# A change to a kernel

A Trainium2 kernel in Tile for eight cores. Each change is traced through the code before it is run; then its result is given, and at the end why.

## The inputs

From the reference program:

~~~python
D_MODEL = 1024
BATCH = 1
SEQ = 512
DEPTH = 1
HEAD_DIM = 64
N_HEADS_MOBA = 8
N_HEADS_SB = 8
WIDTH_MOBA = N_HEADS_MOBA * HEAD_DIM
WIDTH_SB = N_HEADS_SB * HEAD_DIM
MOBA_BLOCK = 256
MOBA_TOPK = 3
MOBA_Q_CHUNK = 16
SB_Q_BLOCK = 128
REL_BUCKETS = 32
REL_MAX_DIST = 128
NORM_EPS = 1e-6
NEG_INF = -1e30
PROJ_SPLITS = [WIDTH_MOBA] * 4 + [WIDTH_SB] * 4 + [D_MODEL] * 2
IN_WIDTH = sum(PROJ_SPLITS)
SPLIT_POINTS = [int(c) for c in np.cumsum(PROJ_SPLITS)[:-1]]
kernel_name = "hybrid_moba_stickbreaking_block"
_drawn_inputs = setup_float32
def setup_float32(seed: int = 0) -> dict:
    key = jax.random.key(0)
    ks = jax.random.split(key, 10)
    f32 = jnp.float32
    x = jax.random.normal(ks[0], (BATCH, SEQ, D_MODEL), f32)
    norm_w = 1.0 + 0.02 * jax.random.normal(ks[1], (DEPTH, D_MODEL), f32)
    w_in = jax.random.normal(ks[2], (DEPTH, D_MODEL, IN_WIDTH), f32) * D_MODEL ** -0.5
    merge_gate_b = 0.01 * jax.random.normal(ks[3], (DEPTH, 2 * D_MODEL), f32)
    q_norm_w = 1.0 + 0.02 * jax.random.normal(ks[4], (DEPTH, HEAD_DIM), f32)
    k_norm_w = 1.0 + 0.02 * jax.random.normal(ks[5], (DEPTH, HEAD_DIM), f32)
    rel_bias = 0.2 * jax.random.normal(ks[6], (N_HEADS_MOBA, REL_BUCKETS), f32)
    w_up_moba = jax.random.normal(ks[7], (DEPTH, WIDTH_MOBA, D_MODEL), f32) * WIDTH_MOBA ** -0.5
    w_up_sb = jax.random.normal(ks[8], (DEPTH, WIDTH_SB, D_MODEL), f32) * WIDTH_SB ** -0.5
    w_out = jax.random.normal(ks[9], (DEPTH, D_MODEL, D_MODEL), f32) * D_MODEL ** -0.5
    return {"x": x, "norm_w": norm_w, "w_in": w_in, "merge_gate_b": merge_gate_b,
            "q_norm_w": q_norm_w, "k_norm_w": k_norm_w, "rel_bias": rel_bias,
            "w_up_moba": w_up_moba, "w_up_sb": w_up_sb, "w_out": w_out}
def setup_float32(seed=0):
    import zlib
    import numpy as np
    out = dict(_drawn_inputs(seed))
    spreads = {}
    factors = {'norm_w': 7.659,
     'merge_gate_b': 42.633,
     'q_norm_w': 8.0,
     'k_norm_w': 8.0,
     'rel_bias': 6.823}
    for name, (base, spread) in spreads.items():
        noise = np.random.default_rng([zlib.crc32(name.encode()), seed]).standard_normal(out[name].shape)
        drawn = base * np.exp(spread * noise) if base else spread * noise
        out[name] = __import__('jax').numpy.asarray(drawn.astype(out[name].dtype))
    for name, factor in factors.items():
        out[name] = (out[name] * factor).astype(out[name].dtype)
    return out
def setup_inputs():
    return {k: jnp.asarray(v).astype(jnp.bfloat16) for k, v in setup_float32(0).items()}
~~~

## The kernel

This version passes the check below.

~~~python
import math
import ml_dtypes
import numpy as np
import concourse.bass as bass
from concourse import mybir
from concourse.libnrt import PhysicalAddress, get_dma_mask_from_physical, logical_to_physical_core_id
BF = mybir.dt.bfloat16
F32 = mybir.dt.float32
F32R = mybir.dt.float32r
A = mybir.AluOpType
AF = mybir.ActivationFunctionType
AX = mybir.AxisListType
NEG = -1e30
EPS = 1e-6
GROUPS = [list(range(8))]
NW = 384
def input_shard_spec():
    return {"rel_bias": (("core_a", "core_b", "hbm"), None)}
def _bucket(n):
    if n < 16:
        return max(n, 0)
    v = 16 + int(np.float32(np.log(np.float32(n) / np.float32(16.0))) / np.float32(math.log(8.0)) * np.float32(16))
    return min(v, 31)
def _onehot():
    oh = np.zeros((33, NW), np.float32)
    for m in range(NW):
        dist = 255 - m
        oh[32 if dist < 0 else _bucket(dist), m] = 1.0
    oh[31] -= 1.0
    return oh.astype(ml_dtypes.bfloat16)
def kernel(tc, ins, outs):
    nc = tc.nc
    V, S, G, T = nc.vector, nc.scalar, nc.gpsimd, nc.tensor
    nc.scalar.preload_act_table_set("natural_log_exp_and_others")
    oh_dram = nc.inline_tensor(_onehot(), name="onehot_buckets")
    with (
        tc.sbuf_pool(name="sb", bufs=1) as sb,
        tc.psum_pool(name="ps", bufs=8) as pp,
        tc.tile_pool(name="dr", bufs=1, space=bass.MemoryType.DRAM) as dr,
    ):
        def ps(name, dt=F32, n=512):
            return pp.tile([128, n], dt, name=name, tag="b")
        def st(shape, dt, name):
            return sb.tile(shape, dt, name=name)
        x0 = ins["x"][0]
        nw8 = st([8, 128], BF, "nw8")
        rbc = st([32, 1], BF, "rbc")
        qkn = st([128, 1], BF, "qkn")
        rb = st([33, 1], BF, "rb")
        xT = st([128, 8, 512], BF, "xT")
        wqk, wv, wz = (st([128, 8, 2, 64], BF, n) for n in ("wqk", "wv", "wz"))
        wqkb = st([128, 8, 128], BF, "wqkb")
        wg = st([128, 8, 256], BF, "wg")
        oh = st([33, NW], BF, "oh")
        gsm = st([128, 2], BF, "gsm")
        row = st([1, NW], F32R, "row")
        xmy = st([128, 4, 128], BF, "xmy")
        wup = st([128, 8, 1024], BF, "wup")
        wout = [st([128, 8, 256], BF, f"wout{c}") for c in range(4)]
        hT = st([128, 256], F32R, "hT")
        win = ins["w_in"][0].rearrange("(t p) (s c) -> p t s c", p=128, c=512)
        wing = ins["w_in"][0].rearrange("(t p) (s c) -> p t s c", p=128, c=1024)
        ident = st([128, 128], BF, "ident")
        warm = st([128, 512], BF, "warm")
        ones = st([128, 128], BF, "ones")
        blkr = st([128, 128], F32R, "blkr")
        epsr = st([128, 128], F32R, "epsr")
        flip = st([128, 128], F32R, "flip")
        smask = st([128, 256], BF, "smask")
        nincl = st([128, 128], F32R, "nincl")
        nones = st([128, 128], F32R, "nones")
        qm, km, qs, ks = (st([128, 512], F32R, n) for n in ("qm", "km", "qs", "ks"))
        vv = st([128, 4, 128], BF, "vv")
        xr = st([128, 8, 512], F32R, "xr")
        xsq = st([128, 8, 512], BF, "xsq")
        wqkr = st([128, 8, 128], F32R, "wqkr")
        xb = st([128, 8, 512], BF, "xb")
        xh = st([128, 8, 512], BF, "xh")
        nwf = st([128, 8], F32, "nwf")
        og = [st([128, 8, 256], BF, f"og{c}") for c in range(2)]
        qknf = st([128, 1], F32, "qknf")
        nwb = st([128, 8], BF, "nwb")
        R = st([128, 512], F32, "R")
        mcol = st([128, 4], F32R, "mcol")
        identr = st([128, 128], F32R, "identr")
        rcol = st([128, 4], F32, "rcol")
        sq = st([128, 512], F32R, "sq")
        rq = st([128, 512], F32, "rq")
        HS = [slice(0, 256), slice(256, 512)]
        QT = [slice(i * 128, (i + 1) * 128) for i in range(4)]
        def scale_w(eng, dst, src, k0, k1):
            n = dst.shape[2]
            eng.tensor_tensor(dst[:, k0:k1, :], src[:, k0:k1].rearrange("p t g c -> p t (g c)"),
                              nwb[:, k0:k1].unsqueeze(2).broadcast_to([128, k1 - k0, n]), op=A.mult)
        E = mybir.EngineType
        with tc.manual_schedule(engines={E.SP, E.PE, E.DVE, E.Activation, E.Pool}):
            nc.sync.dma_start_transpose(out=xT[:, 0:4, :], in_=x0[:, 0:512])
            nc.sync.dma_start_transpose(out=xT[:, 4:6, :], in_=x0[:, 512:768])
            nc.sync.dma_start_transpose(out=xT[:, 6:8, :], in_=x0[:, 768:1024])
            pid = nc.sync.partition_id()
            rbd = ins["rel_bias"][:, :]
            def load_w(eng, p, w, s0, s1):
                for g, s in enumerate((s0, s1)):
                    eng.dma_start(out=w[:, :, g] if len(w.shape) == 4 else w[:, :, g * 64:(g + 1) * 64],
                                  in_=win[:, :, s, bass.ds(p * 64, 64)])
            gpid = nc.gpsimd.partition_id()
            apid = nc.scalar.partition_id()
            def load_g(eng, p, w, g, s, ks):
                eng.dma_start(out=w[:, ks, g], in_=win[:, ks, s, bass.ds(p * 64, 64)])
            load_g(G, gpid, wqk, 0, 0, slice(0, 4))
            load_g(S, apid, wqk, 1, 1, slice(0, 4))
            S.dma_start(out=nw8[:], in_=ins["norm_w"][0].rearrange("(t p) -> t p", p=128))
            S.dma_start(out=rbc[0:32, :], in_=rbd.rearrange("o r -> r o"))
            load_g(G, gpid, wqk, 0, 0, slice(4, 8))
            load_g(S, apid, wqk, 1, 1, slice(4, 8))
            V.memset(warm[:], 0.0)
            S.dma_start(out=oh[:], in_=oh_dram[:, :])
            nc.sync.dma_start(out=qkn[0:64, :], in_=ins["q_norm_w"].rearrange("o r -> r o"))
            nc.sync.dma_start(out=qkn[64:128, :], in_=ins["k_norm_w"].rearrange("o r -> r o"))
            load_w(nc.sync, pid, wv, 2, 6)
            load_w(nc.sync, pid, wz, 3, 7)
            G.memset(ident[:], 0.0)
            G.affine_select(out=ident[:], in_=ident[:], compare_op=A.not_equal, fill=1.0, base=0,
                            pattern=[[-1, 128]], channel_multiplier=1)
            load_w(G, gpid, wqkb, 4, 5)
            V.memset(rb[:], NEG)
            V.memset(ones[:], 1.0)
            V.memset(blkr[:].bitcast(F32), 0.0)
            V.memset(blkr[0:64, 0:64].bitcast(F32), 1.0 / 64)
            V.memset(blkr[64:128, 64:128].bitcast(F32), 1.0 / 64)
            V.memset(nones[:].bitcast(F32), -1.0)
            V.memset(smask[:], 0.0)
            V.tensor_copy(identr[:], ident[:])
            V.tensor_scalar(epsr[:], ident[:], EPS, None, op0=A.mult)
            def mk_xb(k):
                V.tensor_scalar(xb[:, k, :], xT[:, k, :], nwf[:, k:k + 1], None, op0=A.mult)
            p_w = ps("p_w")
            def warmup(n, w=512):
                for _ in range(n):
                    T.matmul(p_w[:, 0:w], lhsT=warm[:, 0:128], rhs=warm[:, 0:w], start=True, stop=True)
            warmup(72, 64)
            p_s = pp.tile([128, 8], BF, name="p_s", tag="b")
            T.transpose(p_s[:], nw8[:], ident[0:8, 0:8])
            V.tensor_copy(xr[:, 0, :], xT[:, 0, :])
            V.tensor_copy(xr[:, 1, :], xT[:, 1, :])
            V.tensor_copy(nwb[:], p_s[:])
            V.tensor_copy(nwf[:], p_s[:])
            V.tensor_scalar(rb[0:32, :], rbc[0:32, :], 8.0, None, op0=A.mult)
            G.tensor_copy(xr[:, 2, :], xT[:, 2, :])
            warmup(2)
            def bias_row2():
                rd = row[:].bitcast(F32)
                nc.sync.dma_start(out=hT[:].bitcast(F32), in_=bass.AP(rd.tensor, rd.offset, [list(rd.ap[0]), [1, 128], [1, 256]]))
            wov = ins["w_out"][0].rearrange("(t p) d -> p t d", p=128)
            def load_out(c, t0=0, t1=8):
                nc.sync.dma_start(out=wout[c][:, t0:t1, :], in_=wov[:, t0:t1, c * 256:(c + 1) * 256])
            def late_loads():
                bias_row2()
                for g in range(2):
                    nc.sync.dma_start(out=wg[:, :, g * 128:(g + 1) * 128],
                                      in_=wing[:, :, 4 + g, bass.ds(pid * 128, 128)])
                for h in range(2):
                    nc.sync.dma_start(out=xmy[h * 64:(h + 1) * 64],
                                      in_=x0[bass.ds(pid * 64, 64), :].rearrange("p (c h f) -> p c h f", h=2, f=128)[:, :, h])
                nc.sync.dma_start(out=wup[0:64], in_=ins["w_up_moba"][0].rearrange("(h p) d -> p h d", p=64))
                nc.sync.dma_start(out=wup[64:128], in_=ins["w_up_sb"][0].rearrange("(h p) d -> p h d", p=64))
                load_out(0)
                load_out(1)
            p_qk, p_sc = ps("p_qk"), ps("p_sc")
            def mm(p, w, rhs, k, lo=0):
                T.matmul(p[:], lhsT=w[:, k, lo:lo + 128], rhs=rhs[:, k, :], start=(k == 0), stop=(k == 7))
            def mm_sc(k):
                if k == 0:
                    T.matmul(p_sc[:, 0:4], lhsT=warm[:, 0:128], rhs=warm[:, 0:4], start=True, stop=False)
                for t in range(4):
                    T.matmul(p_sc[:, t:t + 1], lhsT=xsq[:, k, QT[t]], rhs=ones[:, 0:1], start=False, stop=False)
                if k == 7:
                    T.matmul(p_sc[:, 0:4], lhsT=warm[:, 0:128], rhs=warm[:, 0:4], start=False, stop=True)
            for k in range(7):
                S.activation(xsq[:, k, :], xT[:, k, :], AF.Square)
            mm_sc(0)
            mm_sc(1)
            for k in range(0, 4, 2):
                scale_w(V, wqkr, wqk, k, k + 2)
            V.tensor_copy(xr[:, 3, :], xT[:, 3, :])
            V.tensor_copy(xr[:, 4, :], xT[:, 4, :])
            for g in range(2):
                V.tensor_tensor(wqkr[:, 4:8, g * 64:(g + 1) * 64], wqk[:, 4:8, g],
                                nwb[:, 4:8].unsqueeze(2).broadcast_to([128, 4, 64]), op=A.mult)
            V.tensor_copy(xr[:, 6, :], xT[:, 6, :])
            V.tensor_tensor(xsq[:, 7, :], xT[:, 7, :], xT[:, 7, :], op=A.mult)
            for k in (5, 7):
                G.tensor_copy(xr[:, k, :], xT[:, k, :])
            G.memset(flip[:].bitcast(F32), 0.0)
            G.affine_select(out=flip[:].bitcast(F32), in_=flip[:].bitcast(F32), compare_op=A.not_equal, fill=1.0, base=-127,
                            pattern=[[1, 128]], channel_multiplier=1)
            for c in range(2):
                m = smask[:, c * 128:(c + 1) * 128]
                G.affine_select(out=m, in_=m, compare_op=A.is_gt, fill=NEG, base=0,
                                pattern=[[1, 128]], channel_multiplier=-1)
            G.memset(nincl[:].bitcast(F32), -1.0)
            G.affine_select(out=nincl[:].bitcast(F32), in_=nincl[:].bitcast(F32), compare_op=A.is_ge, fill=0.0,
                            base=0, pattern=[[-1, 128]], channel_multiplier=1)
            mm(p_qk, wqkr, xr, 0)
            mm(p_qk, wqkr, xr, 1)
            mm_sc(2)
            mm(p_qk, wqkr, xr, 2)
            mm(p_qk, wqkr, xr, 3)
            mm_sc(3)
            mm_sc(4)
            p_r0 = ps("p_r0")
            T.matmul(p_r0[0:1, 0:NW], lhsT=rb[:], rhs=oh[:], start=True, stop=True)
            S.copy(row[:], p_r0[0:1, 0:NW])
            mm(p_qk, wqkr, xr, 4)
            mm(p_qk, wqkr, xr, 5)
            mm_sc(5)
            mm(p_qk, wqkr, xr, 6)
            mm_sc(6)
            mm_sc(7)
            mm(p_qk, wqkr, xr, 7)
            for k in range(3):
                mk_xb(k)
            V.tensor_scalar(mcol[:], p_sc[:, 0:4], 1.0 / 1024, EPS, op0=A.mult, op1=A.add)
            for h in range(2):
                S.activation(sq[:, HS[h]], p_qk[:, HS[h]], AF.Square)
            late_loads()
            for k in range(3, 8):
                mk_xb(k)
            V.tensor_copy(qknf[:], qkn[:])
            p_qkb = ps("p_qkb")
            mrow = [mcol[:, t:t + 1].broadcast_to([128, 128]) for t in range(4)]
            p_mse = ps("p_mse")
            p_ms = [ps("p_ms0"), ps("p_ms1")]
            for t in range(4):
                T.matmul(p_mse[:, QT[t]], lhsT=mrow[t], rhs=identr[:], start=True, stop=True)
            mm(p_qkb, wqkb, xb, 0)
            for h in range(2):
                T.matmul(p_ms[h][:, 0:256], lhsT=blkr[:], rhs=sq[:, HS[h]], start=True, stop=False)
                for t in range(2):
                    T.matmul(p_ms[h][:, QT[t]], lhsT=mrow[2 * h + t], rhs=epsr[:], start=False, stop=(t == 1))
            for k in range(1, 8):
                mm(p_qkb, wqkb, xb, k)
            S.activation(R[:], p_mse[:], AF.Ln)
            S.activation(rcol[:], mcol[:].bitcast(F32), AF.Ln)
            for h in range(2):
                S.activation(rq[:, HS[h]], p_ms[h][:, 0:256], AF.Ln)
            for h in range(2):
                S.activation(rq[:, HS[h]], rq[:, HS[h]], AF.Exp, scale=-0.5)
            S.activation(R[:], R[:], AF.Exp, scale=-0.5)
            S.activation(rcol[:], rcol[:], AF.Exp, scale=-0.5)
            S.preload_act_table_set("softplus")
            def q_moba(h):
                V.scalar_tensor_tensor(qm[0:64, HS[h]], in0=p_qk[0:64, HS[h]], scalar=qknf[0:64, :],
                                       in1=rq[0:64, HS[h]], op0=A.mult, op1=A.mult)
            def k_moba(h):
                V.scalar_tensor_tensor(km[0:64, HS[h]], in0=p_qk[64:128, HS[h]], scalar=qknf[64:128, :],
                                       in1=rq[64:128, HS[h]], op0=A.mult, op1=A.mult)
            q_moba(0)
            k_moba(0)
            q_moba(1)
            V.scalar_tensor_tensor(qs[64:128, :], in0=p_qkb[0:64, :], scalar=0.125, in1=R[0:64, :],
                                   op0=A.mult, op1=A.mult)
            V.tensor_tensor(ks[64:128, :], p_qkb[64:128, :], R[64:128, :], op=A.mult)
            k_moba(1)
            mgb = ins["merge_gate_b"].rearrange("o (g d) -> (o g) d", g=2)
            G.dma_start(out=gsm[:], in_=mgb[:, bass.ds(gpid * 128, 128)].rearrange("g p -> p g"))
            for k in range(8):
                G.tensor_tensor(xh[:, k, :], xb[:, k, :], R[:], op=A.mult)
            for c in range(2):
                G.memset(og[c][:], 0.0)
            p_v = ps("p_v")
            def mm_v(t):
                for k in range(8):
                    T.matmul(p_v[:, QT[t]], lhsT=xb[:, k, QT[t]], rhs=wv[:, k].rearrange("p g c -> p (g c)"),
                             start=(k == 0), stop=(k == 7))
            p_z = ps("p_z")
            def mm_z(k0, k1):
                for k in range(k0, k1):
                    T.matmul(p_z[:], lhsT=wz[:, k].rearrange("p g c -> p (g c)"), rhs=xb[:, k, :],
                             start=(k == 0), stop=(k == 7))
            mm_z(0, 7)
            sA, zB, zC, zA, sB, sC = (ps(n) for n in ("sA", "zB", "zC", "zA", "sB", "sC"))
            sreg = [sA[:, 0:128], sA[:, 128:384], sB[:, 0:384], sC[:, 0:512]]
            def zmm(out, t, c0, start):
                T.matmul(out, lhsT=ks[64:128, QT[t]], rhs=qs[64:128, c0:512], start=start, stop=False)
            def smm(i, start):
                T.matmul(sreg[i], lhsT=qm[0:64, QT[i]], rhs=km[0:64, 0:128 * (i + 1)], start=start, stop=False)
            def near(i, stop=True):
                n, w = 128 * (i + 1), 128 * min(i + 1, 2)
                T.matmul(sreg[i][:, n - w:n], lhsT=flip[:], rhs=hT[:, 256 - w:256], start=False, stop=stop)
            zmm(zB[:, 128:512], 1, 128, True)
            smm(1, True)
            smm(0, False)
            zmm(zB[:, 0:128], 3, 384, False)
            smm(2, True)
            zmm(zC[:, 0:256], 2, 256, True)
            smm(3, True)
            zmm(zA[:], 0, 0, True)
            T.matmul(zB[:, 0:256], lhsT=ident[:], rhs=smask[:, 0:256], start=False, stop=True)
            T.matmul(zC[:, 0:128], lhsT=ident[:], rhs=smask[:, 0:128], start=False, stop=True)
            T.matmul(zA[:, 0:128], lhsT=ident[:], rhs=smask[:, 0:128], start=False, stop=True)
            near(1, False)
            near(0)
            near(2)
            near(3)
            zreg = {"B": (zB[:, 0:512], slice(0, 512)), "C": (zC[:, 0:256], slice(512, 768)),
                    "A": (zA[:, 0:512], slice(768, 1280))}
            spos = {3: slice(0, 128), 1: slice(128, 512), 2: slice(512, 768), 0: slice(768, 1280)}
            sp = st([128, 1280], F32R, "sp")
            wT = st([128, 1280], BF, "wT")
            def suffix(b, later):
                for out, j in later:
                    T.matmul(out, lhsT=nones[:], rhs=sp[:, spos[j]], start=False, stop=False, skip_group_check=True)
                T.matmul(zreg[b][0], lhsT=nincl[:], rhs=sp[:, zreg[b][1]], start=False, stop=True,
                         skip_group_check=True)
            def weights(b):
                S.activation(wT[:, zreg[b][1]], zreg[b][0], AF.Exp)
            for b in "BCA":
                S.activation(sp[:, zreg[b][1]], zreg[b][0], AF.Softplus)
            S.preload_act_table_set("exp_and_others")
            zs = st([128, 512], F32, "zs")
            sg = st([128, 512], F32, "sg")
            sz = st([128, 512], F32, "sz")
            mx = st([128, 4], F32, "mx")
            den = st([128, 4], F32, "den")
            P = [st([128, 128 * (i + 1)], BF, f"P{i}") for i in range(4)]
            pT = st([128, 10, 128], BF, "pT")
            def rowmax(i):
                V.reduce_max(mx[:, i:i + 1], sreg[i], axis=AX.X)
                V.tensor_scalar(mx[:, i:i + 1], mx[:, i:i + 1], -0.125, None, op0=A.mult)
            mm_z(7, 8)
            for i in range(4):
                rowmax(i)
            for t in range(3):
                mm_v(t)
            suffix("C", [(zC[:, 128:256], 3)])
            suffix("B", [(zB[:, 384:512], 3), (zB[:, 256:512], 2)])
            suffix("A", [(zA[:, 384:512], 3), (zA[:, 256:512], 2), (zA[:, 128:512], 1)])
            for i in range(4):
                S.activation(P[i][:], sreg[i], AF.Exp, scale=0.125, bias=mx[:, i:i + 1], accum_out=den[:, i:i + 1])
            def norm(i):
                V.reciprocal(den[:, i:i + 1], den[:, i:i + 1])
                V.tensor_scalar(P[i][:], P[i][:], den[:, i:i + 1], None, op0=A.mult)
            norm(0)
            norm(1)
            V.tensor_tensor(zs[:], p_z[:], R[:], op=A.mult)
            norm(2)
            norm(3)
            off = (0, 1, 3, 6)
            PT = [pp.tile([128, 8, 128], BF, name=f"PT{c}", tag="b") for c in range(2)]
            def tr(i):
                for j in range(i + 1):
                    T.transpose(PT[i // 2][:, off[i] + j - (3 if i >= 2 else 0), :], P[i][:, QT[j]], ident[:])
            def evac(c):
                b0, n = ((0, 3), (3, 7))[c]
                V.tensor_copy(pT[:, b0:b0 + n, :], PT[c][:, 0:n, :])
            p_g = [ps("p_g0"), ps("p_g1")]
            gsrc = st([128, 2, 8, 64], BF, "gsrc")
            gbf = st([128, 2], F32, "gbf")
            def gate_logits(g, k0, k1):
                for k in range(k0, k1):
                    mm(p_g[g], wg, xh, k, g * 128)
            def gate_tanh(g):
                S.activation(gsrc[:, g].rearrange("p s f -> p (s f)"), p_g[g][:], AF.Tanh, scale=0.5,
                             bias=gbf[:, g:g + 1])
            V.tensor_scalar(gbf[:], gsm[:], 0.5, None, op0=A.mult)
            for b in "CBA":
                weights(b)
            tr(0)
            tr(1)
            mm_v(3)
            evac(0)
            V.tensor_tensor(vv[:], p_v[:].rearrange("p (t c) -> p t c", t=4),
                            rcol[:].unsqueeze(2).broadcast_to([128, 4, 128]), op=A.mult)
            gate_logits(0, 0, 1)
            tr(2)
            tr(3)
            evac(1)
            gate_logits(0, 1, 4)
            S.activation(sg[:], zs[:], AF.Tanh, scale=0.5)
            p_oab = ps("p_oab")
            ob = p_oab[64:128, :]
            T.matmul(ob[:, 128:512], lhsT=vv[:, 1, 64:128], rhs=wT[:, spos[1]], start=True, stop=False)
            T.matmul(ob[:, 256:512], lhsT=vv[:, 2, 64:128], rhs=wT[:, spos[2]], start=False, stop=False)
            T.matmul(ob[:, 384:512], lhsT=vv[:, 3, 64:128], rhs=wT[:, spos[3]], start=False, stop=False)
            T.matmul(ob[:, 128:512], lhsT=vv[:, 0, 64:128], rhs=wT[:, 896:1280], start=False, stop=True)
            T.matmul(ob[:, 0:128], lhsT=vv[:, 0, 64:128], rhs=wT[:, 768:896], start=True, stop=True)
            def pv(i):
                for j in range(i + 1):
                    T.matmul(p_oab[0:64, QT[i]], lhsT=vv[:, j, 0:64], rhs=pT[:, off[i] + j, :], start=(j == 0), stop=(j == i))
            for i in range(4):
                pv(i)
            V.scalar_tensor_tensor(sz[:], in0=sg[:], scalar=1.0, in1=zs[:], op0=A.add, op1=A.mult)
            osrc = st([128, 8, 64], BF, "osrc")
            V.scalar_tensor_tensor(osrc[:].rearrange("p s f -> p (s f)"), in0=p_oab[:], scalar=0.5, in1=sz[:],
                                   op0=A.mult, op1=A.mult)
            V.tensor_copy(wout[2][0:1, 0, 0:1], osrc[0:1, 0, 0:1])
            V.tensor_copy(wout[2][0:1, 4, 0:1], osrc[0:1, 0, 0:1])
            gate_logits(0, 4, 8)
            gate_tanh(0)
            gate_logits(1, 0, 8)
            gate_tanh(1)
            act = st([128, 8, 64], BF, "act")
            gate = st([128, 2, 8, 64], BF, "gate")
            with tc.collective(replica_groups=GROUPS, shared_outs=[act[:], gate[:]], sems=3) as cc:
                inc = cc.remote_dma_broadcast_einops(act[:], osrc[:], remote_sem=cc.sems[0],
                                                     rearrange="R p S f -> S p R f")
                ginc = [cc.remote_dma_broadcast_einops(gate[:, g], gsrc[:, g], remote_sem=cc.sems[1 + g],
                                                       rearrange="R p S f -> S p R f") for g in range(2)]
                cc.wait_inc(cc.sems[0], inc, acquire=[act[:]])
                for g in range(2):
                    cc.wait_inc(cc.sems[1 + g], ginc[g], acquire=[gate[:, g]])
            load_out(2, 0, 4)
            load_out(2, 4, 8)
            gs = st([128, 512], BF, "gs")
            base = st([128, 8, 64], BF, "base")
            late = st([128, 8, 64], BF, "late")
            y = st([128, 8, 64], BF, "y")
            gf = gate[:].rearrange("p g s f -> p g (s f)")
            basef, latef, yf = (t[:].rearrange("p s f -> p (s f)") for t in (base, late, y))
            ysb = [st([128, 512], BF, f"ysb{g}") for g in range(2)]
            for q in range(4):
                pair = [ps(f"p_ya{q}"), ps(f"p_yb{q}")]
                for d2 in range(2):
                    d = 2 * q + d2
                    for h in range(8):
                        for rows, p in ((slice(0, 64), pair[0]), (slice(64, 128), pair[1])):
                            T.matmul(p[:, d2 * 64:(d2 + 1) * 64], lhsT=wup[rows, h, d * 128:(d + 1) * 128],
                                     rhs=act[rows, h, :], start=(h == 0), stop=(h == 7))
                cs = slice(q * 128, (q + 1) * 128)
                S.copy(ysb[0][:, cs], pair[0][:, 0:128])
                S.activation(ysb[1][:, cs], pair[1][:, 0:128], AF.Copy, scale=0.5)
                if q == 0:
                    V.tensor_scalar(gs[:], gf[:, 0], 0.5, 0.5, op0=A.mult, op1=A.add)
                    for t0 in (0, 4):
                        V.tensor_copy(wout[3][0:1, t0, 0:1], gsrc[0:1, 1, 0, 0:1])
                        load_out(3, t0, t0 + 4)
                if q < 2:
                    V.tensor_tensor(basef[:, cs], ysb[0][:, cs], gs[:, cs], op=A.mult)
                    V.tensor_tensor(basef[:, cs], basef[:, cs], ysb[1][:, cs], op=A.add)
            b3 = slice(384, 512)
            a1, a2 = slice(0, 256), slice(256, 384)
            V.tensor_tensor(latef[:, a1], ysb[1][:, a1], gf[:, 1, a1], op=A.mult)
            G.tensor_tensor(latef[:, a2], ysb[1][:, a2], gf[:, 1, a2], op=A.mult)
            V.tensor_tensor(basef[:, a2], ysb[0][:, a2], gs[:, a2], op=A.mult)
            V.tensor_tensor(basef[:, a2], basef[:, a2], ysb[1][:, a2], op=A.add)
            V.tensor_tensor(basef[:, b3], ysb[0][:, b3], gs[:, b3], op=A.mult)
            V.scalar_tensor_tensor(latef[:, b3], in0=gf[:, 1, b3], scalar=1.0, in1=ysb[1][:, b3], op0=A.add, op1=A.mult)
            for hs in (slice(0, 384), b3):
                V.tensor_tensor(yf[:, hs], basef[:, hs], latef[:, hs], op=A.add)
            p_o = [ps(f"p_o{c}") for c in range(4)]
            o = [st([128, 128], BF, f"o{c}") for c in range(4)]
            for c in range(4):
                terms = [(y, d) for d in range(8)]
                if c == 0:
                    terms = [(t, d) for ds in (range(4), range(4, 6), range(6, 8)) for t in (base, late) for d in ds]
                for n, (src, d) in enumerate(terms):
                    for h in range(2):
                        T.matmul(p_o[c][h * 64:(h + 1) * 64, 0:128], lhsT=src[:, d, :],
                                 rhs=wout[c][:, d, h * 128:(h + 1) * 128], start=(n == 0), stop=(n == len(terms) - 1))
                if c:
                    V.tensor_tensor(o[c - 1][:], p_o[c - 1][:, 0:128], xmy[:, c - 1, :], op=A.add)
            V.tensor_tensor(o[3][:], p_o[3][:, 0:128], xmy[:, 3, :], op=A.add)
            ov = outs[0][0].rearrange("(r p) (c f) -> c p r f", p=64, c=4)
            ogs = [og[c // 2][(c % 2) * 64:(c % 2 + 1) * 64] for c in range(4)]
            with tc.collective(replica_groups=GROUPS, shared_outs=ogs, sems=4) as cc:
                for arm in tc.SwitchCoreId([E.Pool, E.SP]):
                    rank = arm.logical % 8
                    base = arm.logical - rank
                    phys = [logical_to_physical_core_id(base + r, arm.node_id_4, trn_type="TRN2") for r in range(8)]
                    dst = PhysicalAddress.from_phys(phys[0], node_id=arm.node_id_4)
                    masks = [get_dma_mask_from_physical(p, phys[0]) for p in phys]
                    for c in range(4):
                        for h in range(2):
                            cc.remote_dma(ogs[c][:, rank, h * 128:(h + 1) * 128], o[c][h * 64:(h + 1) * 64, :],
                                          remote_sem=cc.sems[c], pid=dst.pnc, routing_id=dst.rid,
                                          dma_engine_mask=masks[rank])
                    if rank == 0:
                        for c in range(4):
                            cc.wait_inc(cc.sems[c], 2 * sum(m.bit_count() for m in masks), acquire=[ogs[c]])
                        for c in range(4):
                            nc.sync.dma_start(out=ov[c], in_=ogs[c])
~~~

## The check

Each version is built for the chip and then run in the instruction-level simulator with its race detector on. The run must end, and the outputs must be finite and agree with the reference within bounds. A version can fail by a data race, a semaphore race, a deadlock, NaN or inf, wrong values, a read of memory that it has not written, or a refusal by the build. The simulator fills memory that was never written with NaN and refuses most reads of bytes that still belong to an earlier tile. Tile gives a tile its slot at its first write; tiles of one tag take their slots in the order in which the code first writes them, while other ready work may be reordered; a deadlock over slots is found when the kernel is built.

## Change 1, to the kernel above

~~~diff
--- before.py
+++ after.py
@@ -64,7 +64,7 @@
         warm = st([128, 512], BF, "warm")
         ones = st([128, 128], BF, "ones")
         blkr = st([128, 128], F32R, "blkr")
-        epsr = st([128, 128], F32R, "epsr")
+        msum = st([128, 512], F32, "msum")
         flip = st([128, 128], F32R, "flip")
         smask = st([128, 256], BF, "smask")
         nincl = st([128, 128], F32R, "nincl")
@@ -131,7 +131,6 @@
             V.memset(nones[:].bitcast(F32), -1.0)
             V.memset(smask[:], 0.0)
             V.tensor_copy(identr[:], ident[:])
-            V.tensor_scalar(epsr[:], ident[:], EPS, None, op0=A.mult)
             def mk_xb(k):
                 V.tensor_scalar(xb[:, k, :], xT[:, k, :], nwf[:, k:k + 1], None, op0=A.mult)
             p_w = ps("p_w")
@@ -218,35 +217,38 @@
             mm_sc(6)
             mm_sc(7)
             mm(p_qk, wqkr, xr, 7)
-            for k in range(3):
+            for k in range(2):
                 mk_xb(k)
             V.tensor_scalar(mcol[:], p_sc[:, 0:4], 1.0 / 1024, EPS, op0=A.mult, op1=A.add)
             for h in range(2):
                 S.activation(sq[:, HS[h]], p_qk[:, HS[h]], AF.Square)
             late_loads()
-            for k in range(3, 8):
+            for k in range(2, 6):
                 mk_xb(k)
-            V.tensor_copy(qknf[:], qkn[:])
             p_qkb = ps("p_qkb")
             mrow = [mcol[:, t:t + 1].broadcast_to([128, 128]) for t in range(4)]
             p_mse = ps("p_mse")
-            p_ms = [ps("p_ms0"), ps("p_ms1")]
+            p_ms = ps("p_ms")
+            mm(p_qkb, wqkb, xb, 0)
             for t in range(4):
                 T.matmul(p_mse[:, QT[t]], lhsT=mrow[t], rhs=identr[:], start=True, stop=True)
-            mm(p_qkb, wqkb, xb, 0)
             for h in range(2):
-                T.matmul(p_ms[h][:, 0:256], lhsT=blkr[:], rhs=sq[:, HS[h]], start=True, stop=False)
-                for t in range(2):
-                    T.matmul(p_ms[h][:, QT[t]], lhsT=mrow[2 * h + t], rhs=epsr[:], start=False, stop=(t == 1))
+                T.matmul(p_ms[:, HS[h]], lhsT=blkr[:], rhs=sq[:, HS[h]], start=True, stop=True)
+            for h in range(2):
+                V.scalar_tensor_tensor(msum[:, HS[h]], in0=p_mse[:, HS[h]], scalar=EPS, in1=p_ms[:, HS[h]],
+                                       op0=A.mult, op1=A.add)
+            for k in range(6, 8):
+                mk_xb(k)
+            V.tensor_copy(qknf[:], qkn[:])
             for k in range(1, 8):
                 mm(p_qkb, wqkb, xb, k)
             S.activation(R[:], p_mse[:], AF.Ln)
             S.activation(rcol[:], mcol[:].bitcast(F32), AF.Ln)
+            S.activation(R[:], R[:], AF.Exp, scale=-0.5)
             for h in range(2):
-                S.activation(rq[:, HS[h]], p_ms[h][:, 0:256], AF.Ln)
+                S.activation(rq[:, HS[h]], msum[:, HS[h]], AF.Ln)
             for h in range(2):
                 S.activation(rq[:, HS[h]], rq[:, HS[h]], AF.Exp, scale=-0.5)
-            S.activation(R[:], R[:], AF.Exp, scale=-0.5)
             S.activation(rcol[:], rcol[:], AF.Exp, scale=-0.5)
             S.preload_act_table_set("softplus")
             def q_moba(h):
@@ -257,10 +259,10 @@
                                        in1=rq[64:128, HS[h]], op0=A.mult, op1=A.mult)
             q_moba(0)
             k_moba(0)
-            q_moba(1)
             V.scalar_tensor_tensor(qs[64:128, :], in0=p_qkb[0:64, :], scalar=0.125, in1=R[0:64, :],
                                    op0=A.mult, op1=A.mult)
             V.tensor_tensor(ks[64:128, :], p_qkb[64:128, :], R[64:128, :], op=A.mult)
+            q_moba(1)
             k_moba(1)
             mgb = ins["merge_gate_b"].rearrange("o (g d) -> (o g) d", g=2)
             G.dma_start(out=gsm[:], in_=mgb[:, bass.ds(gpid * 128, 128)].rearrange("g p -> p g"))
@@ -278,31 +280,33 @@
                 for k in range(k0, k1):
                     T.matmul(p_z[:], lhsT=wz[:, k].rearrange("p g c -> p (g c)"), rhs=xb[:, k, :],
                              start=(k == 0), stop=(k == 7))
-            mm_z(0, 7)
+            mm_z(0, 5)
             sA, zB, zC, zA, sB, sC = (ps(n) for n in ("sA", "zB", "zC", "zA", "sB", "sC"))
             sreg = [sA[:, 0:128], sA[:, 128:384], sB[:, 0:384], sC[:, 0:512]]
-            def zmm(out, t, c0, start):
-                T.matmul(out, lhsT=ks[64:128, QT[t]], rhs=qs[64:128, c0:512], start=start, stop=False)
-            def smm(i, start):
-                T.matmul(sreg[i], lhsT=qm[0:64, QT[i]], rhs=km[0:64, 0:128 * (i + 1)], start=start, stop=False)
-            def near(i, stop=True):
+            T.matmul(zB[:, 0:256], lhsT=ident[:], rhs=smask[:, 0:256], start=True, stop=False)
+            T.matmul(zC[:, 0:128], lhsT=ident[:], rhs=smask[:, 0:128], start=True, stop=False)
+            T.matmul(zA[:, 0:128], lhsT=ident[:], rhs=smask[:, 0:128], start=True, stop=False)
+            for i in (1, 0, 2, 3):
                 n, w = 128 * (i + 1), 128 * min(i + 1, 2)
-                T.matmul(sreg[i][:, n - w:n], lhsT=flip[:], rhs=hT[:, 256 - w:256], start=False, stop=stop)
-            zmm(zB[:, 128:512], 1, 128, True)
-            smm(1, True)
-            smm(0, False)
-            zmm(zB[:, 0:128], 3, 384, False)
-            smm(2, True)
-            zmm(zC[:, 0:256], 2, 256, True)
-            smm(3, True)
-            zmm(zA[:], 0, 0, True)
-            T.matmul(zB[:, 0:256], lhsT=ident[:], rhs=smask[:, 0:256], start=False, stop=True)
-            T.matmul(zC[:, 0:128], lhsT=ident[:], rhs=smask[:, 0:128], start=False, stop=True)
-            T.matmul(zA[:, 0:128], lhsT=ident[:], rhs=smask[:, 0:128], start=False, stop=True)
-            near(1, False)
-            near(0)
-            near(2)
-            near(3)
+                T.matmul(sreg[i][:, n - w:n], lhsT=flip[:], rhs=hT[:, 256 - w:256], start=(i != 0), stop=False)
+            def zmm(z, o, t, c0, c1, stop=False):
+                T.matmul(z[:, o:o + c1 - c0], lhsT=ks[64:128, QT[t]], rhs=qs[64:128, c0:c1], start=False, stop=stop)
+            def smm(i, c0, c1, stop=False):
+                T.matmul(sreg[i][:, c0:c1], lhsT=qm[0:64, QT[i]], rhs=km[0:64, c0:c1], start=False, stop=stop)
+            zmm(zB, 128, 1, 128, 256)
+            smm(1, 0, 256)
+            zmm(zB, 256, 1, 256, 512)
+            smm(0, 0, 128, True)
+            zmm(zB, 0, 3, 384, 512, True)
+            mm_z(5, 7)
+            smm(2, 0, 128)
+            zmm(zC, 0, 2, 256, 384)
+            smm(2, 128, 384, True)
+            zmm(zC, 128, 2, 384, 512, True)
+            smm(3, 0, 256)
+            zmm(zA, 0, 0, 0, 128)
+            smm(3, 256, 512, True)
+            zmm(zA, 128, 0, 128, 512, True)
             zreg = {"B": (zB[:, 0:512], slice(0, 512)), "C": (zC[:, 0:256], slice(512, 768)),
                     "A": (zA[:, 0:512], slice(768, 1280))}
             spos = {3: slice(0, 128), 1: slice(128, 512), 2: slice(512, 768), 0: slice(768, 1280)}
@@ -372,11 +376,11 @@
             evac(0)
             V.tensor_tensor(vv[:], p_v[:].rearrange("p (t c) -> p t c", t=4),
                             rcol[:].unsqueeze(2).broadcast_to([128, 4, 128]), op=A.mult)
-            gate_logits(0, 0, 1)
+            gate_logits(0, 0, 2)
             tr(2)
             tr(3)
             evac(1)
-            gate_logits(0, 1, 4)
+            gate_logits(0, 2, 5)
             S.activation(sg[:], zs[:], AF.Tanh, scale=0.5)
             p_oab = ps("p_oab")
             ob = p_oab[64:128, :]
@@ -396,7 +400,7 @@
                                    op0=A.mult, op1=A.mult)
             V.tensor_copy(wout[2][0:1, 0, 0:1], osrc[0:1, 0, 0:1])
             V.tensor_copy(wout[2][0:1, 4, 0:1], osrc[0:1, 0, 0:1])
-            gate_logits(0, 4, 8)
+            gate_logits(0, 5, 8)
             gate_tanh(0)
             gate_logits(1, 0, 8)
             gate_tanh(1)
~~~

### Trace

1. The diff in order.
 - `epsr` ([128,128] F32R) goes; `msum` ([128,512] F32) arrives. The write of `epsr` goes.
 - `mk_xb` is regrouped 0-1, 2-5, 6-7; `qknf` copy moves later.
 - `p_ms` becomes one tile of tag "b" instead of two; `mm(p_qkb, wqkb, xb, 0)` moves ahead of the `p_mse` matmuls; the eps matmuls go.
 - Two `V.scalar_tensor_tensor` write `msum` from `p_mse` and `p_ms`; the `Ln` of `rq` reads `msum`; the `R` Exp moves up.
 - `q_moba(1)` moves behind `qs` and `ks`.
 - `mm_z(0, 7)` splits into 0-5 and 5-7; masks and near-bias matmuls come first, with `start=True` on all but the near-bias matmul of i=0; `zmm` and `smm` are cut by columns.
 - `gate_logits(0, …)` is cut 0-2, 2-5, 5-8.

2. Names and space. `epsr` was read only by the removed eps matmul. SBUF changes by 2048 - 512 = +1536 B per partition. The big tiles (xr 16 KiB, wup 16, wout 16, six of 8 KiB and the rest) come to roughly 165 KiB against about 208 usable, so space closes.

3. Do the regrouped `mk_xb` calls still fill `xb` before its readers? k = 0, 1, then 2..5, then 6, 7: all eight once. `mm(p_qkb, …, 0)` reads k=0 from the first group; k=7 is read after the last group in program order. V's last group stands behind the `msum` writes, which wait for `p_mse` and `p_ms`. Those matmuls stand on PE before `mm(p_qkb, …, 1)`, so no cycle forms. `qknf` is written before `q_moba(0)` on the same queue.

4. Slots of tag "b", eight of them. First writes: p_w, p_s, p_sc, p_qk, p_r0, p_qkb, p_mse, p_ms fill eight. Then p_z, zB, zC, zA need four; p_w, p_s, p_sc, p_r0 have their last readers earlier (warmup, the `nwb`/`nwf` copies, `mcol`, `S.copy(row…)`). Then sA, sB, sC and p_v need four more: p_ms ends at `msum`, p_mse at `msum` and the `R` Ln, p_qkb at `ks`, p_qk at `k_moba(1)`. None of those readers waits for a score matmul. PE can block at `near` for i=3, yet V moves on by itself. No deadlock.

5. Written bits in zB. The mask matmul with `start=True` on columns 0:256 clears the whole bank on all four quadrants and sets 0:256, as the Trainium skill's PSUM page describes the zero region. `zmm(zB, 128, 1, 128, 256)` adds on the mask's second half. `zmm(zB, 256, 1, 256, 512)` finds clear bits and overwrites. `zmm(zB, 0, 3, 384, 512, True)` adds on the first half. The result equals mask plus scores in every column. zC: mask 0:128, then add 0:128, overwrite 128:256. zA: mask 0:128, add 0:128, overwrite 128:512.

6. The s banks. Is sA cleared twice? The loop order is 1, 0, 2, 3 with `start=(i != 0)`. i=1: n=256, w=256, sA[:,128:384], clears the bank. i=0: n=128, w=128, sA[:,0:128], `start=False`, bits clear, overwrite. `smm(1, 0, 256)` and `smm(0, 0, 128, True)` add. i=2: bias at sB[:,128:384]; `smm(2, 0, 128)` overwrites, `smm(2, 128, 384, True)` adds. i=3: bias at sC[:,256:512]; `smm(3, 0, 256)` overwrites, the last adds. One clear per bank, so the suspicion fails. Stops on part of a bank were already made for zC and zA in the earlier version.

7. Row tiles: `smm` uses rows 0-63 and `zmm` rows 64-127, but they write different banks; mask and bias matmuls use all 128 rows and so overlap each of them. No bank gets two disjoint row tiles.

8. Moved Vector work. `smm(2, …)` reads qm columns 256:384, from `q_moba(1)`; `smm(3, 256, 512)` reads km half 1, from `k_moba(1)`. Both stand before PE's use in program order and carry tracked dependencies. `mm_z` covers 0-4, 5-6, 7; `start` at k=0 and `stop` at k=7 remain. `gate_logits` covers 0..7 with `gate_tanh(0)` after.

9. `p_ms` in one bank: half 0 is `start=True, stop=True`, half 1 the same. The second clear removes bits, not data, and no later matmul adds to half 0. Good.

10. The new operands of `msum`. The line is `V.scalar_tensor_tensor(msum[:, HS[h]], in0=p_mse[:, HS[h]], scalar=EPS, in1=p_ms[:, HS[h]], …)`. Where do the two tensor inputs live? `p_mse` and `p_ms` both come from `ps(…)`, the PSUM pool. The other two-input Vector lines pair one PSUM tensor with an SBUF one: `p_qk` with `rq`, `p_qkb` with `R`, `p_z` with `R`, `p_oab` with `sz`. The Trainium skill's PSUM page says a VectorE instruction may take at most one tensor input from PSUM; with two, trn2 reads the second as zeros without an error. Only pointer scalars and certain match pairs are excepted; this is neither.

11. What follows by arithmetic if it runs with that behaviour? msum = 1e-6·mse + 0, so `rq` becomes about 1000/sqrt(mse) rather than 1/sqrt(ms + 1e-6·mse). Finite values, but q and k are far too large and the MoBA softmax changes. If both inputs were honoured the identity would hold: p_mse[m,n] = mcol[n], and EPS times it is what the eps matmul added. Whether the builder rejects the operand pair is not printed; the rule makes it an operand that the hardware does not allow, and a build check meets it before any value exists.

12. Weighing. Slots, bits, moved reads and regrouped loops all close. One fault stands, on every schedule: two PSUM tensor inputs in one Vector instruction. A refusal at build is met first; wrong values come second, should the builder let it through. The forecast is a build refusal.

Verdict before the run: the build refuses it (chance of passing: 17 in 100).

### Result

The version was refused by the build.

~~~text
AssertionError: scalar_tensor_tensor: in0 and in1 cannot both be in PSUM; an instruction reads at most one non-scalar input from PSUM (copy one to SBUF first)
~~~

## Why change 1 failed

Another version passed the same check. Against the failing version:

~~~diff
--- before.py
+++ after.py
@@ -64,7 +64,7 @@
         warm = st([128, 512], BF, "warm")
         ones = st([128, 128], BF, "ones")
         blkr = st([128, 128], F32R, "blkr")
-        msum = st([128, 512], F32, "msum")
+        msum, mse = (st([128, 512], F32, n) for n in ("msum", "mse"))
         flip = st([128, 128], F32R, "flip")
         smask = st([128, 256], BF, "smask")
         nincl = st([128, 128], F32R, "nincl")
@@ -232,11 +232,11 @@
             mm(p_qkb, wqkb, xb, 0)
             for t in range(4):
                 T.matmul(p_mse[:, QT[t]], lhsT=mrow[t], rhs=identr[:], start=True, stop=True)
+            S.activation(mse[:], p_mse[:], AF.Copy, scale=EPS)
             for h in range(2):
                 T.matmul(p_ms[:, HS[h]], lhsT=blkr[:], rhs=sq[:, HS[h]], start=True, stop=True)
             for h in range(2):
-                V.scalar_tensor_tensor(msum[:, HS[h]], in0=p_mse[:, HS[h]], scalar=EPS, in1=p_ms[:, HS[h]],
-                                       op0=A.mult, op1=A.add)
+                V.tensor_tensor(msum[:, HS[h]], p_ms[:, HS[h]], mse[:, HS[h]], op=A.add)
             for k in range(6, 8):
                 mk_xb(k)
             V.tensor_copy(qknf[:], qkn[:])
@@ -257,10 +257,10 @@
             def k_moba(h):
                 V.scalar_tensor_tensor(km[0:64, HS[h]], in0=p_qk[64:128, HS[h]], scalar=qknf[64:128, :],
                                        in1=rq[64:128, HS[h]], op0=A.mult, op1=A.mult)
+            V.scalar_tensor_tensor(qs[64:128, :], in0=p_qkb[0:64, :], scalar=0.125, in1=R[0:64, :],
+                                   op0=A.mult, op1=A.mult)
             q_moba(0)
             k_moba(0)
-            V.scalar_tensor_tensor(qs[64:128, :], in0=p_qkb[0:64, :], scalar=0.125, in1=R[0:64, :],
-                                   op0=A.mult, op1=A.mult)
             V.tensor_tensor(ks[64:128, :], p_qkb[64:128, :], R[64:128, :], op=A.mult)
             q_moba(1)
             k_moba(1)
~~~

The refused line is `V.scalar_tensor_tensor(msum[:, HS[h]], in0=p_mse[:, HS[h]], scalar=EPS, in1=p_ms[:, HS[h]], op0=A.mult, op1=A.add)`. Both tensor inputs come from `ps(...)`, that is `pp`, the PSUM pool, and `EPS` is an immediate, so nothing takes either tensor off the count. The rule is in the message, "an instruction reads at most one non-scalar input from PSUM", and the Trainium skill's PSUM page states the same limit for VectorE. The message names the instruction type and `in0`/`in1` but no tiles; this is the only `scalar_tensor_tensor` in the version with PSUM in both places. The assertion depends on operand memory alone, so no schedule avoids it.

Before the change, PE made the sum: the `epsr` matmuls accumulated onto the `blkr` product in `p_ms[h]`, and ScalarE read the result as one PSUM input.

The repair allocates `mse` in SBUF and fills it by `S.activation(mse[:], p_mse[:], AF.Copy, scale=EPS)`. `V.tensor_tensor(msum[:, HS[h]], p_ms[:, HS[h]], mse[:, HS[h]], op=A.add)` then has one PSUM input and one SBUF input. The sum is still `p_ms + EPS * p_mse`, so this is a cure, not a silenced check.

On a chip. The build refuses this version, so no program exists and nothing reaches a chip.

The trace in hindsight. The forecast was right, and for the real cause. Step 10 decided it by tracing both operands to the PSUM pool.

Step 2 is false in "six of 8 KiB": four tiles are that size (`xT`, `xsq`, `xb`, `xh`), while the two `og` tiles take 4 KiB each. Space still closes.

Step 4 is false in two details: `p_w` has no reader, only the `warmup` matmuls that write it, and `near` is a function that the change removes, so the matmul meant is the i=3 one in the new bias loop. The slots still close.

Step 10 is false in "The other two-input Vector lines pair one PSUM tensor with an SBUF one": several read SBUF twice, such as the `xsq[:, 7, :]` product and the `sz` line.

Step 11 left open whether the builder rejects the pair; the message settles that. Its `rq` of about 1000/sqrt(mse) is not run. The trace named no second fault; the slots, written bits and column cuts it closed stand unchanged in the version that passed.

To carry over. When a change moves a sum from PE accumulation to a VectorE instruction, trace each tensor input to its pool: at most one may be in PSUM, and an immediate scalar does not alter that count.
